# A change to a kernel

A Trainium2 kernel in raw Bass. Each change is traced through the code before it is run; then its result is given, and at the end why.

## The inputs

From the reference program:

~~~python
D_MODEL = 1024
BATCH = 1
SEQ = 256
DEPTH = 2
HEAD_DIM = 64
N_HEADS = D_MODEL // HEAD_DIM
SB_HEADS = N_HEADS // 4
DIL_HEADS = N_HEADS - SB_HEADS
DIL_PATTERNS = ((128, 1), (512, 4), (2048, 16))
DIL_GROUP_HEADS = DIL_HEADS // len(DIL_PATTERNS)
OUT_WIDTH = (SB_HEADS + DIL_GROUP_HEADS) * HEAD_DIM
BLOCK = 128
N_BUCKETS = 32
MAX_DISTANCE = 2048
D_FF = 2816
RWKV_HEAD = 64
RWKV_HEADS = D_MODEL // RWKV_HEAD
D_DECAY_LORA = 64
D_AAA_LORA = 64
D_GATE_LORA = 160
NORM_EPS = 1e-6
GN_EPS = 64e-5
NEG_INF = -1e30
N_EVEN = (DEPTH + 1) // 2
N_ODD = DEPTH // 2
GRID_W = 64
CTX_LEN = 256
Q_BLOCK = 128
ROPE_THETA = 10000.0
EPS = 1e-6
N_MOD = 6
N_BRANCH = 3
CONV_DIM = 512
CONV_WIDTH = 31
MLA_HEADS = 8
MLA_Q_RANK = 384
MLA_KV_RANK = 256
MLA_NOPE = 64
MLA_ROPE = 32
MLA_V = 64
MLA_QK = MLA_NOPE + MLA_ROPE
GQA_HEADS = 8
GQA_KV_HEADS = 2
GQA_HEAD_DIM = 64
GQA_GROUP = GQA_HEADS // GQA_KV_HEADS
FFN_CONV_WIDTH = 3
MLA_SCALE = MLA_QK ** -0.5
def setup_inputs(seed=0):
    out = dict(first_inputs(seed))
    for name, value in second_inputs(seed + 1).items():
        if name != "x":
            out[name + "_2"] = value
    return out
def setup_inputs(seed=0):
    import zlib
    import numpy as np
    out = dict(_drawn_inputs(seed))
    spreads = {}
    factors = {'attn_q_norm': 7.578,
     'attn_k_norm': 7.41,
     'rw_w1': 8.0,
     'rw_w2': 8.0,
     'rw_a1': 3.104,
     'rw_a2': 3.08,
     'rw_kk': 5.546,
     'rw_lnx_g': 2.925,
     'rw_lnx_b': 8.0,
     'ctx_2': 4.494,
     'b_mod_2': 5.698,
     'g_norm1_2': 8.0,
     'g_norm2_2': 3.517,
     'b_gate_2': 8.0,
     'conv_dw_b_2': 8.0,
     'conv_ln_g_2': 8.0,
     'conv_ln_b_2': 8.0,
     'g_q_a_2': 8.0,
     'w_q_b_2': 3.815,
     'g_kv_a_2': 8.0,
     'g_mla_q_2': 8.0,
     'g_mla_k_2': 8.0,
     'g_gqa_q_2': 8.0,
     'g_gqa_k_2': 8.0,
     'ffn_dw_b_2': 8.0}
    for name, (base, spread) in spreads.items():
        noise = np.random.default_rng([zlib.crc32(name.encode()), seed]).standard_normal(out[name].shape)
        drawn = base * np.exp(spread * noise) if base else spread * noise
        out[name] = __import__('jax').numpy.asarray(drawn.astype(out[name].dtype))
    for name, factor in factors.items():
        out[name] = (out[name] * factor).astype(out[name].dtype)
    return out
~~~

## The kernel

This version passes the check below. Parts that the changes do not touch are left out, as marked.

~~~python
from contextlib import ExitStack
import concourse.bass as bass
import concourse.mybir as mybir
import numpy as np
F32 = mybir.dt.float32
F32R = mybir.dt.float32r
BF16 = mybir.dt.bfloat16
ALU = mybir.AluOpType
ACT = mybir.ActivationFunctionType
AX_X = mybir.AxisListType.X
P = 128
D = 1024
KT = D // P
S = 256
NT = S // P
HD = 64
FF = 2816
FPAIRS = FF // 256
# ... lines 19 to 21 left out
SB_HEADS, DIL_HEADS, GROUP = 4, 12, 4
# ... lines 23 to 25 left out
CONV, TAPS = 512, 31
QR, KVR = 384, 256
MH, NOPE, ROPE, QK = 8, 64, 32, 96
GH, GKV = 8, 2
DEPTH = 2
ROPE_COLS = 2 * P + 4 * S
FTILES = 3 * FPAIRS
# ... lines 33 to 37 left out
RING = 3
# ... lines 39 to 61 left out
def dilated_valid(head, dist):
    group = head // GROUP
# ... lines 64 to 126 left out
STREAM_H_AT = 29440
# ... lines 128 to 159 left out
def build(nc, d, out, ffn_tiles, stream_tiles):
    tiles = d["weights"].shape[0]
    ctx = ExitStack()
    with ctx:
# ... lines 164 to 195 left out
        latent_parts = [parts("latent_high", 25088, 4, S), parts("latent_low", 26112, 4, S)]
        grouped_parts = [parts("grouped_high", 27264, 4, S), parts("grouped_low", 28288, 4, S)]
        conv_parts = [parts("conv_high", 20992, 4, S), parts("conv_low", 22016, 4, S)]
        branch_parts = [parts("branch_high", 27264, KT, S), parts("branch_low", STREAM_H_AT, KT, S)]
        ps = ctx.enter_context(nc.psum_tensor("ps", [P, 8, 512], F32))
# ... lines 201 to 203 left out
        def C(name, n=P):
            return const[:, CCOL[name]:CCOL[name] + n]
        def carve(at, *shape, parts=P):
            n = int(np.prod(shape))
            v = arena[0:parts, at:at + n]
            if len(shape) == 2:
                v = v.rearrange("p (a b) -> p a b", a=shape[0])
            if len(shape) == 3:
                v = v.rearrange("p (a b c) -> p a b c", a=shape[0], b=shape[1])
            return v
# ... lines 214 to 263 left out
        by_chunk = lambda v: v.rearrange("p m (c t) -> p (m c) t", c=NT)
# ... lines 265 to 267 left out
        T_first = [carve(16384 + 1024 * c, RW_HEADS, HD, parts=HD) for c in range(NT)]
        Tt = [carve(18432, RW_HEADS, P), spare[:, 0, :].rearrange("p (n t) -> p n t", n=RW_HEADS)]
        MATRICES = NT * RW_HEADS
# ... lines 271 to 299 left out
        rden = carve(10468, 2, 2)
        rope = carve(10472, ROPE_COLS)
        rot_m, rot_g = rope[0:QK, 0:QK], rope[:, P:2 * P]
        cos_m, sin_m, cos_g, sin_g = [rope[:, 2 * P + S * i:2 * P + S * (i + 1)] for i in range(4)]
        k_m = carve(11752, MH, 2 * S)
        k_g = carve(15848, 2 * S)
        v_m = carve(16360, 2 * NT, MH * HD)
        v_g = carve(18408, 2 * NT, P)
        gates = carve(18944, 24, S)
        q_m = carve(25088, MH, S)
        q_g = carve(27136, 4, S)
        qa = carve(28160, 3, S)
        kva = carve(28928, 2, S)
        branches = carve(5240, KT, S)
        glu = carve(2048, 4, S + TAPS - 1)
        glu_gate = carve(3192, 4, S)
        conv = carve(4216, 4, S)
        sq_g = carve(5240, 5, S)
        stds = carve(6520, 2, S)
# ... lines 319 to 327 stand in the diff
                   dict(i=2, x=cx, cond=1, layer=1, slot=0, rope=False, full=False, ready="c_ready", need=2),
                   dict(i=3, x=x[:], cond=0, layer=1, slot=S, rope=True, full=True, ready="x_ready", need=8)]
        NORMS = {0: 6, 1: 8, 2: 10, 3: 11}
        FULL = {0: 0, 1: 1, 3: 2}
        HEADS = MH + GH
        MM_STREAM, MM_KEYS = 43, 8
        mm_first = 8 + 27
# ... lines 335 to 346 left out
        mod_in = [sem(f"mod_loaded{i}") for i in range(2)]
        NAMES = """freed const_loaded x_loaded gate_scaled normed_high normed_low squares_added zero_set act_step dve_step pool_step
            sq_ready ss_ready std_ready h_ready x_ready gate_ready up_ready gate_used act_ready last_act down_done bank_done h_scaled
            mm_ready mm_evac proj_ready side_in bias_mm bias_row bias_out bias_ready flip_ready flip_used
            v_ready v_evac qk_sq qk_normed merged_high merged_low sb_z sb_abs sb_log sb_sp sb_neg sb_cum sb_arg sb_w sb_o merged_ready
            dl_s dl_max dl_e dl_p dl_t dl_pt dl_o out_done
            kept_h mix_ready rw_pow rw_decay rw_factor rw_factors rw_sq table_ss table_sqrt table_inverse table_spread rw_r_out rw_rk rw_side bonus_sum bonus_done
# ... lines 354 to 360 stand in the diff
        @block.sync
        def _(sp):
            sp.dma_start(x[:], d["x"].rearrange("p (k t) -> p k t", k=KT)).then_inc(s["x_loaded"], 16)
            sp.dma_start(vec[:], d["vec"]).then_inc(s["x_loaded"], 16)
            for t in range(2):
                sp.dma_start(ring[:, t, :], d["weights"][t]).then_inc(loaded[t], 16)
            sp.dma_start(const[:], d["const"]).then_inc(s["const_loaded"], 16)
            sp.dma_start(ring[:, 2, :], d["weights"][2]).then_inc(loaded[2], 16)
            def refill(first, count, sem, at, step):
                rounds = count // RING
                if rounds > 1:
                    with sp.Fori(0, rounds) as r:
                        for t in range(RING):
                            to = (first + t) % RING
                            sp.wait_ge(sem, at + step * t + r * (step * RING))
                            sp.dma_start(ring[:, to, :], d["weights"][bass.ds(first + RING + t + r * RING, 1)].rearrange("a p n -> (a p) n"))\
                              .then_inc(loaded[to], 16)
                for t in range(rounds * RING if rounds > 1 else 0, count):
                    to = (first + t) % RING
                    sp.wait_ge(sem, at + step * t)
                    sp.dma_start(ring[:, to, :], d["weights"][first + RING + t]).then_inc(loaded[to], 16)
# ... lines 382 to 385 left out
            def behind_halves(t):
                split = t["halves"]
                both = lambda tile: 2 * tile in split and 2 * tile + 1 in split
# ... lines 389 to 401 left out
                refill(t["tile"] + again, upto - again, s["half_low"], t["half"] + split.index(2 * again) + 2, 2)
# ... lines 403 to 417 left out
        def _(pool):
            nc.gpsimd.memset(zero_row[:], 0.0).then_inc(s["zero_set"], 1)
            def ffn(n):
                if n == 0:
                    pool.wait_ge(s["const_loaded"], 16)
                if n == MOD_FFNS - 1:
                    pool.wait_ge(s["y_ready"], 1)
                    pool.dma_start(cx.rearrange("p k t -> p (k t)"), d["ctx"]).then_inc(s["side_in"], 16)
                    pool.dma_start(rope, d["rope"]).then_inc(s["side_in"], 16)
                if n:
                    pool.wait_ge(s["x_ready"], (0, 2, 3, 5)[n] * QUARTERS)
                for c in range(2):
                    pool.dma_start(cond_row[c], d["cond"][:, c * D:(c + 1) * D].broadcast_to((P, D))).then_inc(s["cond_in"], 16)
# ... lines 431 to 477 left out
        def _(pe):
# ... lines 479 to 514 left out
            def ffn(n, h_need, ahead=None):
                base, t0, u0 = n * FPAIRS, ffn_tiles[n], n * FTILES
# ... lines 517 to 594 left out
                def down(t, i, buf, j, last=False):
                    pe.wait_ge(s["act_ready"], base + j + 1)
# ... lines 597 to 615 left out
                def pair(half, i, of):
                    t, j = 2 + 3 * half, 2 * i + half
                    bank = 2 * ((half + 1) % 2)
                    project(t, i, bank, of).then_inc(s["gate_ready"], 1)
                    if plain and half == 0 and isinstance(i, int):
                        pe.wait_ge(s["std_ready"], h_need)
                    project(t + 1, i, bank + 1, of).then_inc(s["up_ready"], 1)
# ... lines 623 to 726 left out
            def attention():
# ... lines 728 to 793 left out
                def scores(js):
                    for j in js:
                        if j >= 2:
                            pe.wait_ge(s["dl_pt"], j - 1)
                    for g in range(3):
                        for part in range(2):
                            for j in js:
                                at, r, hh = 1 + 3 * ((j + 1) % 2) + g, rows_of(j), GROUP * g + j
                                q, k = qk[r, 4 + hh // 2, :], qk[r, 10 + hh // 2, :]
                                if part == 0:
                                    pe.matmul(ps[:, at, 0:P], q[:, 0:P], k[:, 0:P], start=True, stop=True)
                                    continue
                                mm = pe.matmul(ps[:, at, P:SBW], q[:, P:S], k, start=True, stop=True)
                                if g == 2:
                                    mm.then_inc(s["dl_s"], 1)
# ... lines 809 to 1189 left out
            def latent_key_sums(t):
                pe.wait_ge(s["mk_sq"], t["i"] + 1)
# ... lines 1192 to 1194 left out
                mm.then_inc(s["mk_ss"], 1)
            def stream(t):
                i, full, slot = t["i"], t["full"], t["slot"]
                flat = lambda v: v.rearrange("p a b -> p (a b)")
# ... lines 1199 to 1224 left out
                if full:
                    def query_sums(at):
# ... lines 1227 to 1229 left out
                        elif at < 14:
                            b, tt = (at - 6) // 2, at % 2
                            to = 2 + 4 * b + tt
# ... lines 1233 to 1243 left out
                for p in range(MH // 4):
# ... lines 1245 to 1252 left out
                for k in range(2):
                    wv = w.take(4)
                    for tt in range(NT):
# ... lines 1256 to 1264 left out
                if full:
                    n = FULL[i]
                    pe.wait_ge(s["mq_sq"], n + 1)
                    def head_sums(at):
                        mm = pe.matmul(ps[:, 6, at:at + 1], halves_of(sq[0:QK, at // 2, :], at % 2), C("ones", 1)[0:QK], start=True, stop=True)
                        if at == 2 * MH - 1:
                            mm.then_inc(s["mq_ss"], 1)
                    split_one((0, 1), among=head_sums)
                    split_pairs(1)
                    pe.wait_ge(s["q_summed"], n + 1)
                latent_key_sums(t)
                gates_at()
                if t["rope"]:
                    r = 2 * t["layer"]
                    pe.wait_ge(s["mk_std"], i + 1)
                    for b in range(4):
                        mm = pe.matmul(ps[0:QK, 4 + b, :], rot_m, flat(q_m[0:QK, 2 * b:2 * b + 2, :]), start=True, stop=True)
                    mm.then_inc(s["rot_m_done"], 1)
                    gates_at()
                    pe.wait_ge(s["in_normed"], 2 * i + 2)
                    pe.wait_ge(s["rot_used"], r + 1)
                    for b in range(2):
                        pe.matmul(ps[:, 4 + b, :], rot_g, flat(q_g[:, 2 * b:2 * b + 2, :]), start=True, stop=True)
                    pe.matmul(ps[:, 6, 0:S], rot_g, k_g[:, slot:slot + S], start=True, stop=True).then_inc(s["rot_m_done"], 1)
                    gates_at()
                    pe.wait_ge(s["mk_normed"], i + 1)
                    pe.wait_ge(s["rot_used"], r + 2)
                    for b in range(4):
                        mm = pe.matmul(ps[0:QK, 4 + b, :], rot_m, k_m[0:QK, 2 * b:2 * b + 2, slot:slot + S], start=True, stop=True)
                    mm.then_inc(s["rot_m_done"], 1)
# ... lines 1295 to 1297 left out
                keys = slot + S
                base = HEADS * n
                def head(j):
                    if j < MH:
                        return q_m[0:QK, j, :], k_m[0:QK, j, 0:keys], j // 2, j % 2
                    b, half = (j - MH) // 2, (j - MH) % 2
                    r = slice(half * HD, (half + 1) * HD)
                    return q_g[r, b, :], k_g[r, 0:keys], b, half
                two_banks = lambda j: 2 * ((j + 2) % 3)
                def scores(j):
# ... lines 1308 to 1318 stand in the diff
                                              prob[:, j % 2, tt, c * P:(c + 1) * P], C("ident"))
                    mm.then_inc(s["at_t"], 1)
                def weigh(j, part):
                    pe.wait_ge(s["at_pt"], base + j + 2)
                    if j == MH // 2 and 0 in part:
                        pe.wait_ge(s["mm_evac"], mm_n[0])
                    if j == MH and 0 in part:
                        pe.wait_ge(s["part_high"], 8 * n + 1)
                    for c in part:
                        for i in (j, j + 1):
                            _, _, b, half = head(i)
                            o = ps[half * HD:(half + 1) * HD, 6 + b // 2, (b % 2) * S:(b % 2 + 1) * S]
                            v = v_m[:, c, i * HD:(i + 1) * HD] if i < MH else v_g[:, c, half * HD:(half + 1) * HD]
                            mm = pe.matmul(o, v, pT[i % 4][:, c, :], start=(c == 0), stop=(c == keys // P - 1), skip_group_check=True)
                            if c == keys // P - 1:
                                mm.then_inc(s["at_o"], 1)
                chunks = range(keys // P)
# ... lines 1336 to 1344 left out
                            mm_n[0] += 1
                pe.wait_ge(s["roped"], n + 1)
                scores(0)
                gate_blocks(0, 5)
                pe.wait_ge(s["mm_evac"], mm_n[0])
                scores(1)
                scores(2)
# ... lines 1352 to 1365 stand in the diff
                        for k in range(4):
                            mm = pe.matmul(ps[:, 4, 0:S], C("ones"), conv[:, k, :], start=(k == 0), stop=(k == 3))
                        mm.then_inc(s["glu_sum"], 1)
                    if behind == 2:
                        pe.wait_ge(s["glu_sq"], n + 1)
                        for k in range(4):
                            mm = pe.matmul(ps[:, 5, 0:S], C("ones"), sq[:, k, :], start=(k == 0), stop=(k == 3))
                        mm.then_inc(s["glu_ss"], 1)
                def branch(number, moving, behind=None):
                    pe.wait_ge(s["part_low"], 7 * n + number)
# ... lines 1376 to 1386 left out
                branch(1, latent_parts, behind=channel_sums)
                branch(2, grouped_parts)
# ... lines 1389 to 1397 left out
                pe.wait_ge(s["part_low"], 7 * n + 5)
# ... lines 1399 to 1403 left out
                for q in (2, 3):
                    pe.wait_ge(s["part_low"], 7 * n + 4 + q)
# ... lines 1406 to 1433 left out
        def _(actv):
# ... lines 1435 to 1445 left out
            def norm_root(n, bank, which):
                actv.wait_ge(s["ss_ready"], n + 1)
                a(std[:, which, 0:S], ps[:, bank, 0:S], ACT.Sqrt, bias=NORM_EPS, scale=1.0 / D).then_inc(s["std_ready"], 1)
# ... lines 1449 to 1461 left out
            def splitter(n):
                t0 = ffn_tiles[n]
                def high(t, i=0):
                    at, to = (t0 + t) % RING, (t0 + t) % 2
# ... lines 1466 to 1468 left out
                    for cols in (slice(0, TILE // 2), slice(TILE // 2, TILE)):
                        a(w_parts[:, to, 0, cols], ring[:, at, cols], ACT.Copy).then_inc(s["w_high"], 1)
# ... lines 1471 to 1474 left out
            def ffn(n, h_need, need, ahead=None):
                base = n * FPAIRS
# ... lines 1477 to 1493 left out
                def step(j, buf, i, t, tiles=3):
                    actv.wait_ge(s["gate_ready"], base + j + 1)
                    actv.wait_ge(s["act_ready"], base + j - 1)
# ... lines 1497 to 1524 left out
                if ahead:
                    actv.wait_ge(s["up_ready"], base + FPAIRS)
# ... lines 1527 to 1533 left out
            def high_halves(t, upto):
                while halves[0] < t["half"] + upto:
                    u = halves[0]
                    tile, half = divmod(t["halves"][u - t["half"]], 2)
                    tile += t["tile"]
                    actv.wait_ge(loaded[tile % RING], 16 * (tile // RING + 1))
                    if u >= 3:
                        actv.wait_ge(s["half_used"], u - 1)
                    a(half_parts[:, u % 3, 0, :], ring[:, tile % RING, half * HALF:(half + 1) * HALF], ACT.Copy).then_inc(s["half_high"], 1)
                    halves[0] += 1
            def attention():
# ... lines 1545 to 1548 left out
                def pair(p):
# ... lines 1550 to 1554 left out
                def root(i):
                    actv.wait_ge(s["table_ss"], i + 1)
                    a(qk_root[i], ps[0:ROOTS, 4, 0:S], ACT.Sqrt, bias=NORM_EPS, scale=1.0 / HD).then_inc(s["table_sqrt"], 1)
# ... lines 1558 to 1578 left out
                a(z_abs, ps[:, 4:8, 0:SBW], ACT.Abs, scale=SCALE).then_inc(s["sb_abs"], 1)
# ... lines 1580 to 1621 left out
            def rwkv(h_need):
# ... lines 1623 to 1638 left out
                def keys(p):
# ... lines 1640 to 1666 left out
                a(shrink, cum, ACT.Exp, scale=DECAY).then_inc(s["rw_decay"], 1)
# ... lines 1668 to 1773 left out
                a(head_root, ps[0:ROOTS, 4, 0:S], ACT.Sqrt, bias=GN_EPS, scale=1.0 / HD).then_inc(s["table_sqrt"], 1)
# ... lines 1775 to 1777 left out
            def conv_ffn(n, t):
                base, at = n * FPAIRS, (n - 4) * FPAIRS
                high, _ = splitter(n)
                def step(j, buf, i, t, first=False):
                    def side_out(side, need, done):
                        actv.wait_ge(s[need], base + j + 1)
# ... lines 1784 to 1790 left out
                    if not first:
                        actv.wait_ge(s["act_ready"], base + j - 1)
# ... lines 1793 to 1813 left out
                if ahead:
                    actv.wait_ge(s["up_ready"], base + FPAIRS)
# ... lines 1816 to 1820 left out
            def stream(t):
# ... lines 1822 to 1854 left out
                if i == 3:
                    actv.wait_ge(s["mk_normed"], 3)
# ... lines 1857 to 1859 left out
                a(v_g[:, slot // P:slot // P + NT, :], ps[:, mm_n[0] % 4, :].rearrange("p (m t) -> p m t", m=2)[:, :, 0:P], ACT.Copy)\
# ... lines 1861 to 1865 left out
                if full:
                    high_halves(t, 20)
                actv.wait_ge(s["in_ss"], i + 1)
                root = lambda dst, src, n: a(dst, src, ACT.Sqrt, bias=NORM_EPS, scale=1.0 / n)
                root(stds[:, 0, :], ps[:, 4, 0:S], KVR)
                root(stds[:, 1, :], ps[:, 7, 0:S], HD).then_inc(s["in_std"], 1)
                if not full:
                    high_halves(STREAMS[3], 1)
                    norm_root(NORMS[3], 5, 1)
                    high_halves(STREAMS[3], 2)
                if full:
                    evac(glu[:, 0:2, TAPS // 2:TAPS // 2 + S])
                    evac(glu[:, 2:4, TAPS // 2:TAPS // 2 + S])
                    for p in range(MH // 2):
                        evac(q_m[0:QK, 2 * p:2 * p + 2, :], rows=slice(0, QK), square=sq[0:QK, 2 * p:2 * p + 2, :],
                             squared="mq_sq" if p == MH // 2 - 1 else None, gain=V("g_mla_q", l)[0:QK])
                if full:
                    high_halves(t, 22)
                for p in range(MH // 4):
# ... lines 1885 to 1888 left out
                for tt in range(NT):
# ... lines 1890 to 1902 left out
                if full:
                    n = FULL[i]
                    high_halves(t, 24)
                    actv.wait_ge(s["mq_ss"], n + 1)
                actv.wait_ge(s["mm_evac"], mm_n[0])
                a(sq[0:QK], k_m[0:QK, :, slot:slot + S], ACT.Square).then_inc(s["mk_sq"], 1)
                if not full:
                    high_halves(STREAMS[3], 4)
                if full:
                    merge_gates(0, 2)
                    actv.wait_ge(s["q_summed"], n + 1)
                    a(q_scale, q_sum[:, 0:2 * HEADS], ACT.Sqrt)
                actv.wait_ge(s["in_normed"], 2 * i + 2)
                actv.wait_ge(s["mk_ss"], i + 1)
                root(std_flat, sums, QK).then_inc(s["mk_std"], 1)
                if full:
                    merge_gates(2, 9)
                    high_halves(t, 45)
                    actv.wait_ge(s["glu_gated"], n + 1)
                if not full:
# ... lines 1923 to 1936 stand in the diff
                    actv.wait_ge(s["at_t"], base + j + 1)
                    if j >= 4:
# ... lines 1939 to 1956 stand in the diff
                high_halves(t, 49)
                actv.wait_ge(s["glu_ss"], n + 1)
                root(std[:, 0, 0:S], ps[:, 5, 0:S], CONV).then_inc(s["glu_std"], 1)
                high_halves(t, 52)
                actv.wait_ge(s["glu_norm"], n + 1)
                for k in range(4):
                    link.mark(a(conv[:, k, :], conv[:, k, :], ACT.Silu, bias=V("conv_ln_b", 4 * l + k), scale=V("conv_ln_g", 4 * l + k)))
                link.wait()
                a(conv_parts[0][:], conv, ACT.Copy).then_inc(s["part_high"], 1)
                high_halves(t, 55)
                for p in range(4):
                    high_halves(t, min(56 + p, 58))
                    actv.wait_ge(s["branch_sum"], 4 * n + p + 1)
                    a(branch_parts[0][:, 2 * p:2 * p + 2, :], branches[:, 2 * p:2 * p + 2, :], ACT.Copy).then_inc(s["part_high"], 1)
                high_halves(t, 64)
# ... lines 1972 to 1979 left out
            high_halves(FIRST, 2)
# ... lines 1981 to 1993 left out
        def _(dve):
            link = Link(dve, s["dve_step"])
            tt, ts, stt = nc.vector.tensor_tensor, nc.vector.tensor_scalar, nc.vector.scalar_tensor_tensor
            def norm(n, src, gain):
                dve.wait_ge(s["std_ready"], n + 1)
                link(nc.vector.reciprocal(rstd[:, 0, 0:S], std[:, 0, 0:S]))
# ... lines 2000 to 2003 left out
            def splitter(n):
# ... lines 2005 to 2007 left out
                def low(t, i=0, halves=range(2)):
                    at, to = (t0 + t) % RING, (t0 + t) % 2
                    for half in halves:
                        cols = slice(half * TILE // 2, (half + 1) * TILE // 2)
                        dve.wait_ge(s["w_high"], 2 * (u0 + t) + half + 1 + 12 * i)
                        minus(w_parts[:, to, 1, cols], ring[:, at, cols], w_parts[:, to, 0, cols]).then_inc(s["w_low"], 1)
# ... lines 2014 to 2062 left out
            def ffn(n, h_need, then=None, ahead=None):
                base = n * FPAIRS
# ... lines 2065 to 2084 left out
                def scale_gate(j):
                    dve.wait_ge(s["gate_ready"], base + j + 1)
                    tt(halves_of(silu_g[:, j, :]), halves_of(ps[:, 2 * j, :]), inverse, ALU.mult).then_inc(s["gate_scaled"], 1)
                def scaled_activation(j):
                    dve.wait_ge(s["gate_used"], base + j + 1)
                    link(tt(halves_of(silu_g[:, j, :]), halves_of(silu_g[:, j, :]), inverse, ALU.mult))
                    dve.wait_ge(s["up_ready"], base + j + 1)
                    activation(j, j, silu_g[:, j, :], ps[:, 2 * j + 1, :], True)
                def step(j, buf, i, t, mod=False):
# ... lines 2094 to 2096 left out
                    dve.wait_ge(s["gate_used"], base + j + 1)
                    dve.wait_ge(s["up_ready"], base + j + 1)
# ... lines 2099 to 2154 left out
                for b in range(4):
# ... lines 2156 to 2159 left out
                    else:
                        dve.wait_ge(s["down_done"], base + FPAIRS)
# ... lines 2162 to 2190 left out
            def attention():
# ... lines 2192 to 2194 left out
                flat = lambda v: v.rearrange("p a b -> p (a b)")
# ... lines 2196 to 2210 left out
                def logits(j):
# ... lines 2212 to 2220 left out
                    ts(m, m, -1.0, None, ALU.mult).then_inc(s["dl_max"], 1)
                def shares(j):
                    L = logit[:, j % 2]
                    dve.wait_ge(s["dl_e"], j + 1)
                    link(nc.vector.reciprocal(den[:, j % 2], den[:, j % 2]))
                    ts(L[:, :, 0:P], L[:, :, 0:P], den[:, j % 2, 0:1], None, ALU.mult)
                    ts(L[:, :, P:SBW], L[:, :, P:SBW], den[:, j % 2, 1:2], None, ALU.mult).then_inc(s["dl_p"], 1)
# ... lines 2228 to 2282 left out
            def rwkv(mm0):
                flat = lambda v: v.rearrange("p a b -> p (a b)")
                wide = lambda name: C(name).unsqueeze(1).broadcast_to((P, 4, P))
                rows = [slice(0, HD), slice(HD, P)]
                pair = lambda v, p: flat(v[:, 2 * p:2 * p + 2, :])
# ... lines 2288 to 2336 left out
                tt(cum, cum, mid.unsqueeze(2).broadcast_to((P, 2 * KT, P + 1)), ALU.subtract).then_inc(s["rw_pow"], 1)
# ... lines 2338 to 2450 left out
                for p in range(4):
                    dve.wait_ge(s["gn_sum"], p + 1)
                    stt(out=pair(y, p), in0=ps[:, 4 + p, :], scalar=-1.0 / HD, in1=pair(y, p), op0=ALU.mult, op1=ALU.add).then_inc(s["gn_mean"], 1)
# ... lines 2454 to 2461 left out
                for p in range(4):
# ... lines 2463 to 2469 left out
                    tt(pair(y, p), pair(y, p), pair(rw_bonus, p), ALU.add).then_inc(s["y_ready"], 1)
# ... lines 2471 to 2487 left out
            def conv_ffn(n, t):
                base, at, l = n * FPAIRS, (n - 4) * FPAIRS, t["layer"]
# ... lines 2490 to 2494 left out
                def step(j, buf, i, t, first=False):
# ... lines 2496 to 2509 left out
                    dve.wait_ge(s["gate_used"], base + j + 1)
# ... lines 2511 to 2538 left out
                def last_step():
# ... lines 2540 to 2546 left out
                    dve.wait_ge(s["gate_used"], base + j + 1)
# ... lines 2548 to 2551 left out
                    for r in range(2):
# ... lines 2553 to 2559 left out
                        if r == 0:
                            dve.wait_ge(s["down_done"], base + j - 1)
# ... lines 2562 to 2568 left out
                for m in range(KT):
                    if m == KT - 2:
                        dve.wait_ge(s["down_done"], base + FPAIRS)
# ... lines 2572 to 2584 left out
            def open_ahead(t):
# ... lines 2586 to 2588 left out
                for q in range(QUARTERS):
                    ks = slice(2 * q, 2 * q + 2)
                    tt(h[:, ks, :], scaled_x[:, ks, :], rstd[:, 1:2, 0:S].broadcast_to((P, 2, S)), ALU.mult).then_inc(s["h_scaled"], 1)
                shifted_low(t["layer"], t["cond"], 0, stream_high, stream_low, "stream_h_high", t["i"] + 1, "stream_h_low")
                lows(t, 2)
            def stream(t, mm):
                i, full, slot, l = t["i"], t["full"], t["slot"], t["layer"]
                flat = lambda v: v.rearrange("p a b -> p (a b)")
# ... lines 2597 to 2606 left out
                scale = lambda v, g, r: stt(out=v, in0=v, scalar=g, in1=r, op0=ALU.mult, op1=ALU.mult)
# ... lines 2608 to 2614 left out
                scale(key, V("g_gqa_k", l), stds[:, 1, :]).then_inc(s["in_normed"], 1)
                qf, kf = flat(q_m[0:QK]), k_m[0:QK, :, slot:slot + S]
                def depthwise_conv(blocks, taps=range(TAPS)):
                    for tap in taps:
                        for b in blocks:
                            wt, src = V("conv_w", (TAPS * l + tap) * 4 + b), glu[:, b, tap:tap + S]
                            if tap == 0:
                                link.mark(ts(conv[:, b, :], src, wt, V("conv_b", 4 * l + b), ALU.mult, ALU.add))
                                continue
                            dve.wait_ge(link.sem, link.n - len(blocks) + 1 + (blocks.index(b) if tap == TAPS - 1 else 0))
                            ins = stt(out=conv[:, b, :], in0=src, scalar=wt, in1=conv[:, b, :], op0=ALU.mult, op1=ALU.add)
                            if tap == TAPS - 1:
                                ins.then_inc(s["glu_in"], 1)
                            else:
                                link.mark(ins)
                if full:
# ... lines 2631 to 2638 left out
                    depthwise_conv((0, 1, 2), range(18, 19))
                    dve.wait_ge(s["mq_ss"], n + 1)
                    by_head = lambda v: v.rearrange("p (j t) -> p j t", t=NT)
                    tt(by_head(q_sum[:, 0:2 * MH]), by_head(ps[:, 6, 0:2 * MH]), rank.unsqueeze(1).broadcast_to((P, MH, NT)), ALU.add)\
                        .then_inc(s["q_summed"], 1)
                    for tap in range(19, 23):
                        lows(t, tap + 4)
                        depthwise_conv((0, 1, 2), range(tap, tap + 1))
                if not full:
                    lows(STREAMS[i + 1], 4)
                dve.wait_ge(s["mk_std"], i + 1)
                def key_reciprocals(heads):
                    for j in heads:
                        link.mark(nc.vector.reciprocal(std_m[0:QK, j, :], std_m[0:QK, j, :]))
# ... lines 2653 to 2656 left out
                def scale_keys():
                    link.wait()
                    scale(kf, V("g_mla_k", l)[0:QK], std_m[0:QK]).then_inc(s["mk_normed"], 1)
                if full:
                    link.mark(nc.vector.reciprocal(q_scale, q_scale))
                if not t["rope"]:
                    key_reciprocals(range(MH))
# ... lines 2664 to 2666 left out
                    for tap in range(23, TAPS):
                        depthwise_conv((0, 1, 2), range(tap, tap + 1))
                        lows(t, tap + 12)
                else:
                    over = lambda v, parts, n: v[0:parts].unsqueeze(1).broadcast_to((parts, n, S))
                    fold = lambda v: v.rearrange("p b (m t) -> p (b m) t", m=2)
                    key_reciprocals(range(4))
                    dve.wait_ge(s["rot_m_done"], 3 * l + 1)
                    tt(sq[0:QK], fold(ps[0:QK, 4:8, :]), over(sin_m, QK, MH), ALU.mult).then_inc(s["rot_used"], 1)
                    key_reciprocals(range(4, MH))
                    scale_keys()
                    lows(t, 35)
                    link(tt(q_m[0:QK], q_m[0:QK], over(cos_m, QK, MH), ALU.mult))
                    lows(t, 36)
                    dve.wait_ge(s["rot_m_done"], 3 * l + 2)
                    link.mark(tt(sq_g[:, 0:4, :], fold(ps[:, 4:6, :]), over(sin_g, P, 4), ALU.mult))
                    tt(sq_g[:, 4, :], ps[:, 6, 0:S], sin_g, ALU.mult).then_inc(s["rot_used"], 1)
                    lows(t, 37)
                    dve.wait_ge(s["rot_used"], 2 * l + 1)
                    link(tt(qf, qf, flat(sq[0:QK]), ALU.add))
# ... lines 2687 to 2690 left out
                    dve.wait_ge(s["rot_m_done"], 3 * l + 3)
                    link.mark(tt(sq[0:QK], fold(ps[0:QK, 4:8, :]), over(sin_m, QK, MH), ALU.mult))
                    lows(t, 40)
                    dve.wait_ge(s["mk_normed"], i + 1)
                    link(tt(kf, kf, over(cos_m, QK, MH), ALU.mult))
                    lows(t, 41)
                    dve.wait_ge(s["rot_used"], 2 * l + 2)
                    tt(flat(q_g), flat(q_g), flat(sq_g[:, 0:4, :]), ALU.add)
                    tt(key, key, sq_g[:, 4, :], ALU.add)
                    lows(t, 42)
                    tt(kf, kf, sq[0:QK], ALU.add)
                nc.vector.memset(rden, 0.0).then_inc(s["roped"], 1)
                lows(t, 44)
# ... lines 2704 to 2710 stand in the diff
                def low_part(number, into, whole, ms=slice(0, 4)):
# ... lines 2712 to 2749 stand in the diff
                        at = mm + 31 + 4 * at_b + p
                        dve.wait_ge(s["mm_ready"], at + 1)
                        g, o = flat(gates[:, 8 * b + 2 * p:8 * b + 2 * p + 2, :]), flat(branches[:, 2 * p:2 * p + 2, :])
                        if at_b == 0:
                            tt(o, ps[:, at % 4, :], g, ALU.mult).then_inc(s["mm_evac"], 1)
                        else:
                            tt(g, ps[:, at % 4, :], g, ALU.mult).then_inc(s["mm_evac"], 1)
# ... lines 2757 to 2762 left out
                        if at_b == 2 and p:
                            low_part(3 + p, branch_parts, branches, pair_of(p - 1))
                        if at_b == 1 and p == 1:
                            low_part(3, conv_parts, conv)
                        if at_b == 0 and p == 3:
                            dve.wait_ge(s["glu_std"], n + 1)
                            link(nc.vector.reciprocal(rstd[:, 0, 0:S], std[:, 0, 0:S]))
                            tt(conv, conv, rstd[:, 0, 0:S].unsqueeze(1).broadcast_to((P, 4, S)), ALU.mult).then_inc(s["glu_norm"], 1)
                        if at_b < 2 or p < 3:
                            lows(t, 48 + 4 * at_b + p)
                low_part(7, branch_parts, branches, pair_of(3))
                nc.vector.memset(rden, 0.0).then_inc(s["merged_ready"], 1)
# ... lines 2775 to 2811 left out
def stream_blocks(a, l, full):
    cuts, at = {}, 0
    for name, width in (("value", CONV), ("gate", CONV), ("qa", QR), ("kva", KVR), ("kr", ROPE), ("gq", GH * HD), ("gk", GKV * HD),
# ... lines 2815 to 2822 left out
    keys = [blocks_of(kv_b[:, :, :NOPE].reshape(KVR, -1)), blocks_of(kv_b[:, :, NOPE:].reshape(KVR, -1), "k")]
# ... lines 2824 to 2905 left out
~~~

## The check

Each version is built for the chip and then run in the instruction-level simulator with its race detector on. The run must end, and the outputs must be finite and agree with the reference within bounds. A version can fail by a data race, a semaphore race, a deadlock, NaN or inf, wrong values, a read of memory that it has not written, or a refusal by the build. The simulator fills memory that was never written with NaN and refuses most reads of bytes that still belong to an earlier tile.

## Change 1, to the kernel above

~~~diff
--- before.py
+++ after.py
@@ -319,9 +319,11 @@
         q_sum = carve(8312, 2 * (MH + GH) + 2)
         q_scale = carve(8312 + 2 * (MH + GH) + 2, 2 * (MH + GH))
         std_m = carve(6264, MH, S)
+        den_of = carve(8312, MH + GH, NT)
         prob = carve(5240, 2, 2, 512)
         pT = [carve(7288, 2 * NT, S), glu_gate, carve(0, 2 * NT, S), carve(1024, 2 * NT, S)]
-        latent_sum = carve(STREAM_H_AT, 4, S)
+        weighed = carve(STREAM_H_AT, 4, S)
+        shared = weighed.rearrange("p b s -> p (b s)").rearrange("p (t i d) -> p t i d", t=NT, i=MH)
         attended = ps[:, 6:8, :].rearrange("p b (m t) -> p (b m) t", m=2)
         STREAMS = [dict(i=0, x=cx, cond=1, layer=0, slot=0, rope=False, full=True, ready="c_ready", need=0),
                    dict(i=1, x=x[:], cond=0, layer=0, slot=S, rope=True, full=True, ready="x_ready", need=6),
@@ -354,7 +356,7 @@
             bonus_biased rw_turned rw_v_turned rwA rwA_copied rwA_masked rw_ab diag_kept small_done small_zero small_spread top_B top_Bs top_C top_T rw_x rw_xs rw_u rw_us rw_y rw_s rw_ys rw_ys2 rw_s0
             gn_sum gn_mean gn_sq bonus_gated y_ready
             c_ready cond_in cond_ready mod_used mod_done w_high w_low h_high h_low half_high half_low half_used stream_h_high stream_h_low up_used conv_done silu_ready in_sq in_ss in_std in_normed glu_gated glu_in glu_sum glu_sq glu_ss glu_std glu_norm part_high part_low branch_sum
-            mq_sq mq_ss q_summed mk_sq mk_ss mk_std mk_normed rot_m_done rot_used roped at_s at_max at_e at_p at_t at_pt at_o""".split()
+            mq_sq mq_ss q_summed mk_sq mk_ss mk_std mk_normed rot_m_done rot_used roped at_s at_max at_e at_norm at_t at_pt at_o""".split()
         sems = {n: sem(n) for n in NAMES}
         s = sems
         block = ctx.enter_context(nc.Block())
@@ -1308,11 +1310,21 @@
                     q, k, _, _ = head(j)
                     if j >= 3:
                         pe.wait_ge(s["at_pt"], base + j - 2)
+                    if j == MH + 3:
+                        pe.wait_ge(s["at_norm"], 5 * n + 2)
                     for tt in range(NT):
                         mm = pe.matmul(ps[:, two_banks(j) + tt, 0:keys], q[:, tt * P:(tt + 1) * P], k, start=True, stop=True)
                     mm.then_inc(s["at_s"], 1)
+                def shares(group, pair):
+                    pe.wait_ge(s["at_norm"], 5 * n + 2 * group + 1)
+                    pe.wait_ge(s["at_pt"], base + (MH + 1, HEADS - 2)[group])
+                    for tt in range(NT):
+                        for b in range(4):
+                            to = (b % 2) * S + tt * P
+                            mm = pe.transpose(ps[:, pair + b // 2, to:to + P], flat(shared[:, tt, 2 * b:2 * b + 2, :]), C("ident"))
+                    mm.then_inc(s["at_s"], 1)
                 def turn(j):
-                    pe.wait_ge(s["at_p"], base + j + 1)
+                    pe.wait_ge(s["at_e"], base + j + 1)
                     for c in range(keys // P):
                         for tt in range(NT):
                             mm = pe.transpose(ps[:, two_banks(j) + c // 2, (c % 2) * S + tt * P:(c % 2) * S + (tt + 1) * P],
@@ -1352,14 +1364,18 @@
                 gate_blocks(5, 10)
                 for j in range(HEADS):
                     turn(j)
+                    if j and j + 2 < HEADS:
+                        scores(j + 2)
                     first = j - j % 2 - 2
                     if first >= 0:
                         weigh(first, parts_of[j % 2])
                     else:
                         gate_blocks(10 + 3 * j, 13 + 3 * j)
-                    if j + 3 < HEADS:
-                        scores(j + 3)
+                    if j == MH:
+                        shares(0, two_banks(j))
+                shares(1, two_banks(HEADS))
                 weigh(HEADS - 2, chunks)
+                pe.wait_ge(s["at_norm"], 5 * n + 4)
                 def channel_sums(behind):
                     if behind == 0:
                         pe.wait_ge(s["glu_in"], 4 * (n + 1))
@@ -1923,14 +1939,19 @@
                     return
                 keys, base = slot + S, HEADS * n
                 two_banks = lambda j: 2 * ((j + 2) % 3)
+                def spread_shares(group, pair):
+                    actv.wait_ge(s["at_s"], 18 * n + (12, 18)[group])
+                    a(weighed, ps[:, pair:pair + 2, :].rearrange("p b (m t) -> p (b m) t", m=2), ACT.Copy).then_inc(s["at_norm"], 1)
                 def exponentials(j):
                     actv.wait_ge(s["at_max"], base + j + 1)
                     if j >= 2:
                         actv.wait_ge(s["at_t"], base + j - 1)
                     for tt in range(NT):
                         ins = a(prob[:, j % 2, tt, 0:keys], ps[:, two_banks(j) + tt, 0:keys], ACT.Exp, bias=nmax[:, j % 4, tt:tt + 1],
-                                scale=q_scale[:, 2 * j + tt:2 * j + tt + 1], accum_out=rden[:, j % 2, tt:tt + 1])
+                                scale=q_scale[:, 2 * j + tt:2 * j + tt + 1], accum_out=den_of[:, j, tt:tt + 1])
                     ins.then_inc(s["at_e"], 1)
+                    if j == MH + 2:
+                        spread_shares(0, two_banks(MH))
                 exponentials(0)
                 exponentials(1)
                 for j in range(HEADS):
@@ -1939,18 +1960,18 @@
                         actv.wait_ge(s["at_o"], base + j - 3)
                     a(pT[j % 4][:, 0:keys // P, :], ps[:, two_banks(j):two_banks(j) + keys // S, :].rearrange("p b (c t) -> p (b c) t", c=2), ACT.Copy)\
                         .then_inc(s["at_pt"], 1)
-                    if j == MH + 1:
-                        actv.wait_ge(s["at_o"], base + MH)
-                        a(latent_sum, attended, ACT.Copy).then_inc(s["part_high"], 1)
                     if j == MH + 3:
                         actv.wait_ge(s["part_high"], 8 * n + 1)
-                        a(latent_parts[0][:], latent_sum, ACT.Copy).then_inc(s["part_high"], 1)
+                        a(latent_parts[0][:], weighed, ACT.Copy).then_inc(s["part_high"], 1)
                     if j + 2 < HEADS:
                         exponentials(j + 2)
                     if j == 1:
                         keep_last_gates()
-                actv.wait_ge(s["at_o"], base + HEADS)
-                a(grouped_parts[0][:], attended, ACT.Copy).then_inc(s["part_high"], 1)
+                high_halves(t, 47)
+                actv.wait_ge(s["part_low"], 7 * n + 1)
+                spread_shares(1, two_banks(HEADS))
+                actv.wait_ge(s["at_norm"], 5 * n + 5)
+                a(grouped_parts[0][:], weighed, ACT.Copy).then_inc(s["part_high"], 1)
                 high_halves(t, 48)
                 actv.wait_ge(s["mm_evac"], t["mm"] + 31)
                 a(gates[:, 22:24, :], gates[:, 22:24, :], ACT.Sigmoid)
@@ -2704,7 +2725,7 @@
                 keys, base = slot + S, HEADS * n
                 two_banks = lambda j: 2 * ((j + 2) % 3)
                 def row_max(j):
-                    dve.wait_ge(s["at_s"], base + j + 1)
+                    dve.wait_ge(s["at_s"], 18 * n + j + (j >= MH + 3) + 1)
                     m = nmax[:, j % 4, :]
                     link(nc.vector.tensor_reduce(m, ps[:, two_banks(j):two_banks(j) + 2, 0:keys], AX_X, ALU.max))
                     stt(out=m, in0=m, scalar=-1.0, in1=q_scale[:, 2 * j:2 * j + 2], op0=ALU.mult, op1=ALU.mult).then_inc(s["at_max"], 1)
@@ -2712,38 +2733,48 @@
                     dve.wait_ge(s["part_high"], 8 * n + 1 + number)
                     stt(out=into[1][:, ms, :], in0=whole[:, ms, :], scalar=1.0, in1=into[0][:, ms, :], op0=ALU.mult, op1=ALU.subtract)\
                         .then_inc(s["part_low"], 1)
+                def inverse_sums(group):
+                    dve.wait_ge(s["at_e"], base + MH * group + MH)
+                    of = den_of[:, MH * group:MH * group + MH, :]
+                    link(nc.vector.reciprocal(of, of))
+                    nc.vector.tensor_copy(shared, of.rearrange("p i t -> p t i").unsqueeze(3).broadcast_to((P, NT, MH, HD))).then_inc(s["at_norm"], 1)
+                def weighed_heads(group):
+                    dve.wait_ge(s["at_o"], base + MH * group + MH)
+                    dve.wait_ge(s["at_norm"], 5 * n + 2 * group + 2)
+                    tt(weighed, attended, weighed, ALU.mult).then_inc(s[("part_high", "at_norm")[group]], 1)
                 depthwise_conv((3,), range(4))
                 row_max(0)
                 lows(t, 45)
                 row_max(1)
                 for j in range(HEADS):
-                    dve.wait_ge(s["at_e"], base + j + 1)
-                    link(nc.vector.reciprocal(rden[:, j % 2, :], rden[:, j % 2, :]))
-                    for q in range(NT):
-                        ins = ts(prob[:, j % 2, q, 0:keys], prob[:, j % 2, q, 0:keys], rden[:, j % 2, q:q + 1], None, ALU.mult)
-                    ins.then_inc(s["at_p"], 1)
                     if j + 2 < HEADS:
                         row_max(j + 2)
                     if j == 3:
                         lows(t, 46)
+                    if j == MH - 1:
+                        inverse_sums(0)
+                    if j == MH + 1:
+                        weighed_heads(0)
+                    if j == HEADS - 2:
+                        low_part(1, latent_parts, weighed)
                     if t["rope"] and j < MH:
                         depthwise_conv((0, 1, 2), range(23 + j, 24 + j))
                         if j != 3:
                             depthwise_conv((3,), range(4 + j - (j > 3), 5 + j - (j > 3)))
                     elif t["rope"] and j < HEADS - 3:
-                        depthwise_conv((3,), range(11 + 3 * (j - MH), 14 + 3 * (j - MH)))
-                    elif not t["rope"] and j != 3 and j < HEADS - 3:
-                        depthwise_conv((3,), range(4 + 2 * (j - (j > 3)), 6 + 2 * (j - (j > 3))))
-                low_part(1, latent_parts, latent_sum)
-                depthwise_conv((3,), range(26 if t["rope"] else 28, TAPS))
+                        depthwise_conv((3,), range(11 + 4 * (j - MH), 15 + 4 * (j - MH)))
+                    elif not t["rope"] and j != 3 and j < HEADS - 2:
+                        depthwise_conv((3,), range(4 + 2 * (j - (j > 3)), TAPS if j == HEADS - 3 else 6 + 2 * (j - (j > 3))))
+                inverse_sums(1)
                 lows(t, 47)
+                weighed_heads(1)
                 dve.wait_ge(s["glu_sum"], n + 1)
                 for b in range(4):
                     link.mark(stt(out=conv[:, b, :], in0=ps[:, 4, 0:S], scalar=-1.0 / CONV, in1=conv[:, b, :], op0=ALU.mult, op1=ALU.add))
                 link.wait()
                 tt(flat(sq[:, 0:4, :]), flat(conv), flat(conv), ALU.mult).then_inc(s["glu_sq"], 1)
                 lows(t, 48)
-                low_part(2, grouped_parts, attended)
+                low_part(2, grouped_parts, weighed)
                 pair_of = lambda p: slice(2 * p, 2 * p + 2)
                 for at_b, b in enumerate((1, 2, 0)):
                     for p in range(4):
~~~

### Trace

1. Hunks in order.
- Names: `den_of` (16×2 at 8312, over `q_sum`); `latent_sum` becomes `weighed` (29440, 4×256), with a view `shared` (2,8,64).
- `at_p` becomes `at_norm`.
- PE: `scores` gains a wait, `shares` is new, `turn` waits `at_e`, and scores run two ahead.
- ACT: `spread_shares` is new, sums go to `den_of`, part copies read `weighed`, and `high_halves(t, 47)` is added.
- DVE: `row_max` waits a new count, per-head scaling is gone, `inverse_sums` and `weighed_heads` are new, and conv taps are re-dealt.

2. Does `den_of` destroy live data? It covers 8312..8344. `q_sum` ends at 8346, where `q_scale` starts, so `q_scale` is untouched. `a(q_scale, q_sum[:, 0:2 * HEADS], ACT.Sqrt)` is the last printed read of `q_sum`. Its result passes through DVE's reciprocal and `row_max` to `at_max`, which `exponentials(0)` waits for. That orders the read before the first `accum_out` write. `pT[0]` ends exactly at 8312. The old code reused `rden` without clearing it between heads, so `accum_out` overwrites and needs no zero.

3. `at_s` count: scores give 16 and shares 2, so 18 per `n`. PE issues scores 0, 1, 2, then `scores(j + 2)` from j=1 (score 3) to j=13 (score 15). At j=8 it issues score 10 (count 11), then `shares(0)` (count 12). Score 11 makes 13, and `18*n + 11 + 1 + 1` is 13. Score 15 makes 17 and `shares(1)` 18. `spread_shares` waits (12, 18), which agrees.

4. Banks. `two_banks(8)` = 2, so `shares(0)` writes banks 2, 3 once `at_pt` reaches base+9, meaning pT(8) has left those banks. Score 11 goes to banks 2, 3 and waits `at_norm` 5n+2, the end of ACT's copy. `two_banks(16)` = 0. Head 13 was the last user of banks 0, 1, and `at_pt` base+14 covers its copy. After `weigh(HEADS - 2, chunks)`, PE waits `at_norm` 5n+4 before later work can use banks 0, 1. Head 15's banks 4, 5 are covered by that weigh's `at_pt` base+16, so channel sums in bank 4 are clear.

5. Layout: `shared[:, tt, 2b:2b+2, :]` is 128 tokens by two heads of 64. Transposed, it puts head 2b on partitions 0-63 and 2b+1 on 64-127, at bank `pair + b//2`, column `(b%2)*S + tt*P`. `weigh` puts heads at `half*HD`, bank `6 + b//2`, column `(b%2)*S`. The two match for both groups. The multiply has one PSUM input, and the broadcast copy has three free dims. The Trainium skill's PSUM page allows VectorE one PSUM tensor input, so this is legal.

6. `at_norm` order per `n`: DVE inverse (1), ACT spread (2), DVE inverse (3), ACT spread (4), DVE weigh (5). Inverse(1) follows `weighed_heads(0)`, which waits 2. Spread(1) needs `at_s` 18, and that needs 3. Weigh(1) waits 4. ACT waits 5 before the grouped copy. No increments overlap. `part_high` keeps eight: DVE's first replaces ACT's, and ACT waits 8n+1 before its second.

7. Is there a cycle around j=8..10?
- DVE j=7: `row_max(9)`, then inverse(0) on `at_e` base+8.
- ACT iteration 8: pT(8) needs `at_o` base+5, from weigh(4) on PE at j=6, 7. Then `exponentials(10)` needs `row_max(10)` from DVE j=8 and turn(8). Then spread(0).
- PE j=8: turn(8), score 10, weigh(6) first part, shares(0) on `at_pt` base+9, already given by ACT.
- PE j=9: turn(9), score 11 after spread(0), weigh(6) second part.
- DVE j=9: `row_max(11)`, then `weighed_heads(0)` on `at_o` base+8.
- PE j=10: turn(10), score 12, weigh(8) on `part_high` 8n+1.
Each item depends on an earlier one. At j=11, ACT writes the latent high part. DVE's `low_part(1)` at j=14 waits for it, and `inverse_sums(1)` follows on DVE.

8. Tail: ACT's `high_halves(t, 47)` now precedes spread(1), and PE waits spread(1) before `branch(1)`. Could half 46 wait for a half that only `branch(1)` frees? `if u >= 3: actv.wait_ge(s["half_used"], u - 1)` makes this the sharpest risk. Which halves belong to gates or branches, and where `half_used` is raised, is left out. DVE's `lows(t, 47)` also precedes `weighed_heads(1)`, but ACT's 47 comes before ACT waits on that product, so that pair has no cycle. The printed lines do not settle the `half_used` part.

9. Is `weighed` safe at 29440 if it shares bytes with the stream's h? The first write, inverse(0), waits `at_e` base+8. That follows score 7, which PE issues at j=5 after the last gate blocks at j=1. PE matmuls complete in program order, as the Trainium skill's tensor engine page says, so the gate reads are over. Later rewrites: spread(0) follows `at_s` 12; inverse(1) follows `low_part(1)` on DVE, which had waited ACT's read; spread(1) waits `part_low` 7n+1 and `at_s` 18. `branch_low` starts at the same address, but `low_part(2)` reads `weighed` first and waits `part_high` 8n+3 for ACT's read.

10. Removed waits: DVE no longer waits `at_e` before `row_max(j + 2)`. Is `nmax[:, j % 4]` reused early? `row_max(j+2)` needs score j+2, which waits `at_pt` base+j, hence pT(j-1), hence the exponential of head j-2. Slot reuse is ordered. `prob` is rewritten after `at_t` base+j-1, and `turn` now reads it after `at_e`.

11. Taps of block 3, rope: 0-3, then 4..10 over j=0..7 without 3, then 11-14, 15-18, 19-22, 23-26, 27-30 for j=8..12. All 31 are covered. Without rope: 0-3, pairs from 4 up to 26, 27 at j=12, and 28-30 at j=13. Each `link` wait with one block covers the previous tap. `glu_in` still gets four increments.

12. Values: unnormalised exponentials times V, then times the reciprocal sum, equal the old product. The maximum is subtracted, so the sums stay finite and positive.

13. No fault is found in the printed lines. The riskiest new access is DVE's `shared` write, closed by `at_e` base+8. The open doubt is the half buffers in step 8, which would hang. The forecast is a pass, with deadlock the likeliest alternative.

Verdict before the run: it passes the check (chance of passing: 70 in 100).

### Result

The version deadlocked.

~~~text
DeadlockException: Deadlock detected!
simulate(): machine quiescent with 13 timeline(s) still parked — deadlock:
  Core 0: ACT waits for PE, PE waits for ACT.
  The program has branches, so an instruction said to be still to come may never run.
  Core 0: ACT is stuck at I-15307 (Activation, kernel.py:1558): half_used (Sem219) is 72 and must be >= 73. PE I-7444 (Matmult, kernel.py:676) would add 1, but comes 3 instructions after I-7441, where PE is stuck; 152 more instructions would add to it.
  Core 0: PE is stuck at I-7441 (EventSemaphore, just before kernel.py:676): at_norm (Sem252) is 3 and must be >= 4. ACT I-15310 (Activation, kernel.py:1944) would add 1, but comes 2 instructions after I-15307, where 
~~~

## Trying a fix

Step 8 named this risk: at `half_used` 72, ACT's `high_halves(t, 47)` needs 73, from a PE matmul three instructions past PE's `at_norm` wait (3, needs 4), whose increment is ACT's own `spread_shares(1)`. The message is cut after "where". Spread first, but before the `at_norm` 5 wait, since `lows(t, 47)` precedes `weighed_heads(1)`.

~~~diff
--- before.py
+++ after.py
@@ -1968,7 +1968,7 @@
                     if j == 1:
                         keep_last_gates()
-                high_halves(t, 47)
                 actv.wait_ge(s["part_low"], 7 * n + 1)
                 spread_shares(1, two_banks(HEADS))
+                high_halves(t, 47)
                 actv.wait_ge(s["at_norm"], 5 * n + 5)
                 a(grouped_parts[0][:], weighed, ACT.Copy).then_inc(s["part_high"], 1)
~~~

`spread_shares(1)` needs only `part_low` 7n+1 and `at_s` 18n+18, both available before the stall. It frees PE to raise `half_used` to 73, after which ACT supplies half 47, DVE passes `lows(t, 47)` and `weighed_heads(1)` gives `at_norm` 5n+5. Counts and buffers are unchanged. What remains is a tail fault in left-out lines that the deadlock hid, or a race reported only in a complete run. Chance of passing: 85 in 100.

The patched version passed the check.

The pass confirms that the moved line ends this deadlock in the simulator; the patched version was not run on a chip. The patch cures the fault and adds no wait. It gives up only the conversion of that half ahead of `spread_shares(1, two_banks(HEADS))`. That it must stay before the `at_norm` 5 wait rests on the left-out body of `lows`, and no run tested a later place.

## Why change 1 failed

The rule that decides the case comes from the code: each engine meets its waits in program order. So ACT's increment of `at_norm` may not stand behind a buffer release that PE gives only after waiting for that increment. The release likely comes with a half that the first branch uses.

Before the change, ACT ran this conversion within `high_halves(t, 48)`, after the grouped copy. PE had no wait for later ACT work between `weigh(HEADS - 2, chunks)` and the branches, so it could go on releasing halves.

A chip would hang too, because the Trainium skill's page on debugging hangs lists an unsatisfiable set of semaphore waits as a cause (not run).

The trace in hindsight. Step 8 found the right place and asked the right question, then left it open, and step 13 forecast a pass. Step 8 even set PE's wait for `spread_shares(1)`, the new line `pe.wait_ge(s["at_norm"], 5 * n + 4)`, beside `high_halves(t, 47)`, but it did not follow the `half_used` bound through PE's printed head loop. Step 6 ordered the five `at_norm` increments but left that PE wait out of its dependency list.

The printed code pointed to the cycle. If each half gives one `half_used`, the bound `u - 1` means half u waits until half u - 2 is used. In PE's head loop the last printed `gate_blocks` call is at j = 1. The calls after it are `turn`, `scores`, `weigh` and `shares`, and none takes a weight half. So after the gates nothing printed raises `half_used` until the branches, and those sit behind a wait whose increment ACT reaches only after `high_halves(t, 47)`. Which halves the gates and the branches take is left out, so the printed lines gave a strong suspicion, and the message settled it.

Step 8's remark that DVE's `lows(t, 47)` makes no cycle with ACT's 47 fits the patched version, which passed with DVE's order as it was. But it closed only the pair of ACT and DVE, and left the pair of ACT and PE open.

To carry over. When a change adds a wait on one engine for another's later work, list what the second engine must pass first, buffer-release waits included, and check that no release it needs stands behind the new wait.
